# A change to a kernel

A Trainium2 kernel in Tile for eight cores. Each change is traced through the code before it is run; then its result is given, and at the end why.

## The inputs

From the reference program:

~~~python
D_MODEL = 1024
BATCH = 1
SEQ = 512
DEPTH = 2
N_MIXERS = 2
N_SSD_LAYERS = (DEPTH + 1) // 2
N_DSA_LAYERS = DEPTH // 2
EPS = 1e-6
SSD_EXPAND = 2
SSD_D_INNER = SSD_EXPAND * D_MODEL
SSD_HEAD_DIM = 64
SSD_HEADS = SSD_D_INNER // SSD_HEAD_DIM
SSD_GROUPS = 8
SSD_HEADS_PER_GROUP = SSD_HEADS // SSD_GROUPS
SSD_STATE = 128
SSD_CONV = 4
SSD_CHUNK = 128
SSD_GN = SSD_GROUPS * SSD_STATE
SSD_CONV_DIM = SSD_D_INNER + 2 * SSD_GN
SSD_PROJ = SSD_D_INNER + SSD_CONV_DIM + SSD_HEADS
ATT_HEADS = 16
ATT_KV_HEADS = 4
ATT_Q_PER_KV = ATT_HEADS // ATT_KV_HEADS
ATT_HEAD_DIM = 64
IDX_HEADS = 8
IDX_HEAD_DIM = 64
TOPK_MAX = 256
Q_BLOCK = 128
DSA_Q_END = ATT_HEADS * ATT_HEAD_DIM
DSA_K_END = DSA_Q_END + ATT_KV_HEADS * ATT_HEAD_DIM
DSA_V_END = DSA_K_END + ATT_KV_HEADS * ATT_HEAD_DIM
DSA_QI_END = DSA_V_END + IDX_HEADS * IDX_HEAD_DIM
DSA_KI_END = DSA_QI_END + IDX_HEAD_DIM
DSA_PROJ = DSA_KI_END + IDX_HEADS
MOE_GROUPS = 4
MOE_EXPERTS_PER_GROUP = 4
MOE_TOPK = 2
~~~

The reference program's inputs, by name, type and shape, before any split over the cores:

~~~text
x: bfloat16 [1, 512, 1024]
c: bfloat16 [1, 1024]
ada_w: bfloat16 [2, 1024, 6144]
ada_b: bfloat16 [2, 6144]
norm_mix: bfloat16 [2, 1024]
norm_ffn: bfloat16 [2, 1024]
ssd_w_in: bfloat16 [1, 1024, 6176]
ssd_conv_w: bfloat16 [1, 4, 4096]
ssd_conv_b: bfloat16 [1, 4096]
ssd_dt_bias: bfloat16 [1, 32]
ssd_a_log: bfloat16 [1, 32]
ssd_d: bfloat16 [1, 32]
ssd_norm: bfloat16 [1, 2048]
ssd_w_out: bfloat16 [1, 2048, 1024]
dsa_w_in: bfloat16 [1, 1024, 2120]
dsa_q_norm: bfloat16 [1, 64]
dsa_k_norm: bfloat16 [1, 64]
dsa_w_out: bfloat16 [1, 1024, 1024]
moe_w_group: bfloat16 [2, 1024, 4]
moe_b_group: bfloat16 [2, 4]
moe_w_expert: bfloat16 [2, 1024, 16]
moe_b_expert: bfloat16 [2, 16]
moe_w1: bfloat16 [2, 16, 1024, 256]
moe_w3: bfloat16 [2, 16, 1024, 256]
moe_w2: bfloat16 [2, 16, 256, 1024]
~~~

## The kernel

This version passes the check below. Parts that the changes do not touch are left out, as marked.

~~~python
import concourse.bass as bass
from concourse import mybir
from concourse.masks import make_identity
F32 = mybir.dt.float32
BF = mybir.dt.bfloat16
F16 = mybir.dt.float16
FR = mybir.dt.float32r
I32 = mybir.dt.int32
AF = mybir.ActivationFunctionType
ALU = mybir.AluOpType
AX = mybir.AxisListType
ET = mybir.EngineType
G8 = [list(range(8))]
EPS = 1e-6
NEG = -1e30
def input_shard_spec():
    e8 = ("core_a", "core_b", "hbm")
    return {
        "ada_w": (None, None, e8),
        "ada_b": (None, e8),
        "moe_w1": (None, e8, None, None),
        "moe_w3": (None, e8, None, None),
        "moe_w2": (None, e8, None, None),
    }
def kernel(tc, ins, outs):
    nc = tc.nc
    V, S, PE, GP, SY = nc.vector, nc.scalar, nc.tensor, nc.gpsimd, nc.sync
    out = outs[0]
    pid = nc.partition_id()
    def mm(o, l, r, start, stop, **kw):
        PE.matmul(o, l, r, start=start, stop=stop, **kw)
    def bc(cc, d, s, p, q):
        kind, p = p
        return cc.remote_dma_broadcast_einops(d, s, remote_sem=cc.sems[q], sizes={"a": 16} if "(c a)" in p else None, **{kind: p})
    def gather(dst, src, pat):
        with tc.collective(replica_groups=G8, shared_outs=[d for d in dst], sems=1) as cc:
            tot = 0
            for d, s, p in zip(dst, src, pat):
                tot += bc(cc, d, s, p, 0)
            cc.wait_inc(cc.sems[0], tot, acquire=[d for d in dst])
    from contextlib import ExitStack
    with ExitStack() as es:
        cst = es.enter_context(tc.sbuf_pool(name="cst", bufs=1))
        ps = es.enter_context(tc.psum_pool(name="ps", bufs=8))
        def bank(shape, dt=F32):
            return ps.tile(shape, dt, name="bank", tag="bank")
        identf = cst.tile([128, 128], F32, name="identf")
        identb = cst.tile([128, 128], BF, name="identb")
        make_identity(nc, identb[:])
        io = cst.tile([128, 624], I32, name="io")
        GP.iota(io[:], pattern=[[1, 624]], base=-112, channel_multiplier=0)
        pc = cst.tile([128, 1], I32, name="pc")
        GP.iota(pc[:], pattern=[[0, 1]], base=0, channel_multiplier=1)
        make_identity(nc, identf[:])
        epsc = cst.tile([128, 1], F32, name="epsc")
        V.memset(epsc[:], EPS)
        ones = cst.tile([128, 128], F32, name="ones")
        V.memset(ones[:], 1.0)
        blk = cst.tile([128, 128], F32, name="blk")
        V.memset(blk[:], 0.0)
        V.memset(blk[0:64, 0:64], 1.0)
        V.memset(blk[64:128, 64:128], 1.0)
        onek = cst.tile([1, 128], BF, name="onek")
        V.memset(onek[:], 1.0)
        oner = cst.tile([1, 64], BF, name="oner")
        V.memset(oner[:], 1.0)
        sel = cst.tile([4, 512], F32, name="sel")
        GP.memset(sel[:], 1.0)
        GP.affine_select(out=sel[:], in_=sel[:], pattern=[[1, 512]], compare_op=ALU.is_ge, fill=0.0, base=0, channel_multiplier=-128)
        GP.affine_select(out=sel[:], in_=sel[:], pattern=[[-1, 512]], compare_op=ALU.is_ge, fill=0.0, base=127, channel_multiplier=128)
        ntri = cst.tile([128, 4, 128], BF, name="ntri")
        GP.memset(ntri[:], 0.0)
        GP.affine_select(out=ntri[:], in_=ntri[:], pattern=[[0, 4], [1, 128]], compare_op=ALU.is_ge, fill=NEG, base=0, channel_multiplier=-1)
        dsel = cst.tile([128, 128], F32, name="dsel")
        V.tensor_add(dsel[:, 0:64], identf[:, 0:64], identf[:, 64:128])
        V.tensor_copy(dsel[:, 64:128], dsel[:, 0:64])
        maskb = cst.tile([128, 512], F32, name="maskb")
        x0T = cst.tile([128, 8, 64], F32, name="x0T")
        x1T = cst.tile([128, 8, 64], F32, name="x1T")
        modA = [cst.tile([128, 8, 6], F32, name=f"modA{i}") for i in range(2)]
        vT = cst.tile([128, 52], F32, name="vT")
        aM = [cst.tile([128, 8], F32, name=f"aM{i}") for i in range(4)]
        wr = [cst.tile([128, 8, 20], BF, name=f"wr{i}") for i in range(2)]
        br = [cst.tile([1, 20], BF, name=f"br{i}") for i in range(2)]
        qn = cst.tile([128, 2], F32, name="qn")
        hsq = cst.tile([128, 8, 64], F32, name="hsq")
        xa = cst.tile([128, 8, 64], F32, name="xa")
        aS = cst.tile([128, 8, 64], F32, name="aS")
        sr = cst.tile([128, 4, 64], F32, name="sr")
        hx = cst.tile([128, 2, 8, 64], F16, name="hx")
        rbias = [cst.tile([64, 20], F32, name=f"rbias{n}") for n in range(2)]
        scol = cst.tile([64, 4], F32, name="scol")
        wb = [cst.tile([128, 8], F32, name=f"wb{n}") for n in range(2)]
        shb = [cst.tile([128, 8, 2], BF, name=f"shb{n}") for n in range(3)]
        selc = cst.tile([2, 256], FR, name="selc")
        dum = cst.tile([128, 1], F32, name="dum")
        wp = es.enter_context(tc.sbuf_pool(name="wp", bufs=1))
        w1 = wp.tile([128, 2, 8, 256], BF, name="w1")
        w3 = wp.tile([128, 2, 8, 256], BF, name="w3")
        w2 = wp.tile([128, 2, 2, 1024], BF, name="w2")
        def load_w13(i, e):
            SY.dma_start(out=w1[:, e], in_=ins["moe_w1"][i, e].rearrange("(k p) f -> p k f", p=128))
            SY.dma_start(out=w3[:, e], in_=ins["moe_w3"][i, e].rearrange("(k p) f -> p k f", p=128))
        def load_w2(i):
            for e in range(2):
                SY.dma_start(out=w2[:, e], in_=ins["moe_w2"][i, e].rearrange("(f p) d -> p f d", p=128))
        def mod(i, j):
            return modA[i][:].rearrange("p r j -> p (r j)")[:, 8 * j:8 * j + 8]
        def rsqrt(y, v, n):
            S.activation(y, v, AF.Sqrt, bias=epsc[0:y.shape[0], :], scale=1.0 / n)
            V.reciprocal(y, y)
        pAg = tc.sbuf_pool(name="pA", bufs=1)
        pA = pAg.__enter__()
        t = lambda shape, dt, name, **k: pA.tile(shape, dt, name=name, **k)
        vrow = t([52, 128], BF, "vrow")
        x_sb = t([128, 4, 1024], BF, "x_sb", tag="xsb")
        xv = ins["x"][0].rearrange("(c p) d -> p c d", p=128)
        S.activation(dum[:], epsc[:], AF.Silu)
        S.dma_start(out=vrow[0:8, :], in_=ins["c"][0].rearrange("(k p) -> k p", p=128))
        for h in range(2):
            SY.dma_start(out=x_sb[:, 2 * h:2 * h + 2], in_=xv[:, 2 * h:2 * h + 2])
        adaw = [cst.tile([128, 8, 768], BF, name=f"adaw{i}", tag="adaw") for i in range(2)]
        S.dma_start(out=vrow[40:52, :], in_=ins["ada_b"].rearrange("i (j p) -> (i j) p", p=128))
        S.dma_start(out=vrow[8:24, :], in_=ins["norm_mix"].rearrange("i (k p) -> (i k) p", p=128))
        S.dma_start(out=vrow[24:40, :], in_=ins["norm_ffn"].rearrange("i (k p) -> (i k) p", p=128))
        wib = t([128, 8, 772], BF, "wib", tag="wout")
        win = ins["ssd_w_in"][0].rearrange("(k p) n -> p k n", p=128)
        def load_ada(i):
            for h in range(4):
                SY.dma_start(out=adaw[i][:, 2 * h:2 * h + 2], in_=ins["ada_w"][i].rearrange("(k p) n -> p k n", p=128)[:, 2 * h:2 * h + 2])
        load_ada(0)
        def load_bc(h):
            k = slice(4 * h, 4 * h + 4)
            SY.dma_start(out=wib[:, k, 512:640], in_=win[:, k, bass.ds(pid * 128 + 4096, 128)])
            SY.dma_start(out=wib[:, k, 640:768], in_=win[:, k, bass.ds(pid * 128 + 5120, 128)])
        SY.dma_start(out=wib[:, :, 768:772], in_=win[:, :, bass.ds(pid * 4 + 6144, 4)])
        load_bc(0)
        crow = t([20, 128], BF, "crow")
        nrow = t([1, 256], BF, "nrow")
        def load_conv():
            cw, cbs = ins["ssd_conv_w"][0], ins["ssd_conv_b"]
            SY.dma_start(out=crow[0:4, :], in_=cw[:, bass.ds(pid * 256, 128)])
            SY.dma_start(out=crow[4:8, :], in_=cw[:, bass.ds(pid * 256 + 128, 128)])
            SY.dma_start(out=crow[8:12, :], in_=cw[:, bass.ds(pid * 128 + 2048, 128)])
            SY.dma_start(out=crow[12:16, :], in_=cw[:, bass.ds(pid * 128 + 3072, 128)])
            SY.dma_start(out=crow[16:18, :], in_=cbs[0, bass.ds(pid * 256, 256)].rearrange("(b p) -> b p", p=128))
            SY.dma_start(out=crow[18:19, :], in_=cbs[0:1, bass.ds(pid * 128 + 2048, 128)])
            SY.dma_start(out=crow[19:20, :], in_=cbs[0:1, bass.ds(pid * 128 + 3072, 128)])
            SY.dma_start(out=nrow[:], in_=ins["ssd_norm"][0:1, bass.ds(pid * 256, 256)])
        load_conv()
        h4 = t([4, 3], BF, "h4")
        for q, nm in enumerate(["ssd_dt_bias", "ssd_a_log", "ssd_d"]):
            SY.dma_start(out=h4[:, q:q + 1], in_=ins[nm][0, bass.ds(pid * 4, 4)].rearrange("(t c) -> t c", c=1))
        mloc = [cst.tile([128, 6], F32, name=f"mloc{i}") for i in range(2)]
        wi = cst.tile([128, 8, 772], FR, name="wi", tag="wi")
        xo = t([64, 1024], BF, "xo")
        def load_rest():
            V.tensor_copy(wib[0:1, 0, 0:2], mloc[0][0:1, 0:2])
            V.tensor_copy(wib[0:1, 0, 256:258], mloc[0][0:1, 0:2])
            for c0 in (512, 640):
                V.tensor_copy(wib[0:1, 4, c0:c0 + 2], mloc[0][0:1, 0:2])
            load_bc(1)
            SY.dma_start(out=wib[:, :, 256:512], in_=win[:, :, bass.ds(pid * 256 + 2048, 256)])
            SY.dma_start(out=wib[:, :, 0:256], in_=win[:, :, bass.ds(pid * 256, 256)])
            for c in range(4):
                SY.dma_start(out=xo[16 * c:16 * c + 16, :], in_=ins["x"][0, bass.ds(pid * 16 + 128 * c, 16), :])
            load_ada(1)
            for i in range(2):
                SY.dma_start(out=wr[i][:, :, 0:4], in_=ins["moe_w_group"][i].rearrange("(k p) n -> p k n", p=128))
                SY.dma_start(out=wr[i][:, :, 4:20], in_=ins["moe_w_expert"][i].rearrange("(k p) n -> p k n", p=128))
                SY.dma_start(out=br[i][:, 0:4], in_=ins["moe_b_group"][i:i + 1, :])
                SY.dma_start(out=br[i][:, 4:20], in_=ins["moe_b_expert"][i:i + 1, :])
            for b in range(2):
                SY.dma_start(out=qnb[64 * b:64 * b + 64, 0:1], in_=ins["dsa_q_norm"][0].rearrange("(t c) -> t c", c=1))
                SY.dma_start(out=qnb[64 * b:64 * b + 64, 1:2], in_=ins["dsa_k_norm"][0].rearrange("(t c) -> t c", c=1))
        qnb = cst.tile([128, 2], BF, name="qnb")
        def warm(n, l, r):
            p = bank([128, 512])
            for _ in range(n):
                mm(p[0:l.shape[1], 0:r.shape[1]], l, r, True, True)
        msg = tc.manual_schedule(engines={ET.PE, ET.DVE, ET.Activation, ET.Pool, ET.SP})
        msg.__enter__()
        tp = bank([128, 512], BF)
        ss = t([128, 4], F32, "ss")
        rs = t([128, 4], F32, "rs")
        junks = t([128, 2, 1024], BF, "junks", tag="Xd")
        cond = t([128, 8], F32, "cond")
        chl = t([128, 8, 2], BF, "chl")
        def xstat(c):
            junk = junks[:, c % 2]
            if c % 2:
                V.tensor_tensor_reduce(junk, x_sb[:, c, :], x_sb[:, c, :], 1.0, 0.0, ALU.mult, ALU.add, ss[:, c:c + 1])
            else:
                S.activation(junk, x_sb[:, c, :], AF.Square, accum_out=ss[:, c:c + 1])
        xstat(0)
        xstat(1)
        PE.transpose(tp[:, 0:8], vrow[0:8, :], identb[0:8, 0:8])
        S.activation(cond[:], tp[:, 0:8], AF.Silu)
        S.activation(dum[:], epsc[:], AF.Sqrt)
# ... lines 200 to 203 left out
        rsqrt(rs[:], ss[:], 1024)
        dg = t([128, 4, 128], F32, "dg", tag="prev")
        for c in range(4):
            V.tensor_scalar(dg[:, c], identf[:], rs[:, c:c + 1], None, ALU.mult)
        S.activation(dum[:], epsc[:], AF.Exp)
        tps = [bank([128, 2, 512], BF) for k in range(4)]
        for c in range(4):
            for k in range(8):
                PE.transpose(tps[k // 2][:, k % 2, 128 * c:128 * c + 128], x_sb[:, c, 128 * k:128 * k + 128], identb[:])
        rbp = bank([128, 512])
        def ada_mm(i, h, p):
            for j in range(6):
                for k in range(2 * h, 2 * h + 2):
                    mm(p[:, j, h, :], adaw[i][:, k, 128 * j:128 * j + 128], chl[:, k, :], k % 2 == 0, k % 2 == 1)
        def ada_send(i, p):
            V.tensor_reduce(mloc[i][:], p[:].rearrange("p j h q -> p j (h q)"), axis=AX.X, op=ALU.add)
            V.tensor_add(mloc[i][:], mloc[i][:], vT[:, 40 + 6 * i:46 + 6 * i])
            gather([modA[i][:]], [mloc[i][:]], [("repeat", "R p f -> S p R f")])
        def ada_fin(i):
            V.scalar_tensor_tensor(aM[2 * i][:], mod(i, 1), 1.0, vT[:, 8 + 8 * i:16 + 8 * i], ALU.add, ALU.mult)
            V.scalar_tensor_tensor(aM[2 * i + 1][:], mod(i, 4), 1.0, vT[:, 24 + 8 * i:32 + 8 * i], ALU.add, ALU.mult)
        tp = bank([128, 512], BF)
        PE.transpose(tp[:, 0:52], vrow[:], identb[0:52, 0:52])
        warm(1, identb[:], x_sb[:, 3, 0:512])
        for c in range(4):
            mm(rbp[:, 128 * c:128 * c + 128], ones[:], dg[:, c], True, True)
        rb = t([128, 512], F32, "rb", tag="BT")
        V.tensor_copy(rb[:], rbp[:])
        V.tensor_copy(vT[:], tp[:, 0:52])
        pad = bank([128, 6, 4, 2])
        ada_mm(0, 0, pad)
        ada_mm(0, 1, pad)
        ada_mm(0, 2, pad)
        ada_mm(0, 3, pad)
        hh = cst.tile([128, 8, 512], FR, name="hh", tag="hh")
        xr = [t([128, 4, 512], F32, f"xr{q}", tag=f"xr{q}") for q in range(2)]
        def xmul(k):
            V.tensor_mul(xr[k // 2][:, 2 * (k % 2):2 * (k % 2) + 2, :], tps[k][:], rb[:].unsqueeze(1).to_broadcast([128, 2, 512]))
        def hmul(k, eng):
            if eng is V:
                V.tensor_scalar(hh[:, k, :], xr[k // 4][:, k % 4, :], aM[0][:, k:k + 1], mod(0, 0)[:, k:k + 1], ALU.mult, ALU.add)
            else:
                S.activation(hh[:, k, :], xr[k // 4][:, k % 4, :], AF.Identity, bias=mod(0, 0)[:, k:k + 1], scale=aM[0][:, k:k + 1])
        ada_send(0, pad)
        GP.tensor_copy(wi[:, :, 768:772], wib[:, :, 768:772])
        GP.tensor_copy(wi[:, 0:4, 512:640], wib[:, 0:4, 512:640])
        GP.tensor_copy(wi[:, 0:4, 640:768], wib[:, 0:4, 640:768])
        load_rest()
        wout = t([128, 16, 1024], BF, "wout", tag="wout")
        warm(6, identb[:], x_sb[:, 3, 0:512])
        xmul(0)
        ada_fin(0)
        hmul(0, S)
        h4f = t([4, 3], F32, "h4f")
        V.tensor_copy(h4f[:], h4[:])
        hmul(1, S)
        xmul(1)
        hmul(2, S)
        nA = t([4, 1], F32, "nA")
        S.activation(nA[:], h4f[:, 1:2], AF.Exp)
        S.activation(dum[0:4, :], h4f[:, 0:1], AF.Softplus)
        hmul(3, V)
# ... lines 266 to 268 left out
        dd4 = t([4, 4], F32, "dd4")
        V.tensor_scalar(dd4[:], identf[0:4, 0:4], h4f[:, 2:3], None, ALU.mult)
        xmul(3)
        hmul(6, V)
# ... lines 273 to 278 left out
        for q in range(4):
            SY.dma_start(out=wout[:, 4 * q:4 * q + 4], in_=ins["ssd_w_out"][0].rearrange("(k p) n -> p k n", p=128)[:, 4 * q:4 * q + 4])
        load_w13(0, 0)
        def split_sh(n, i, j):
            V.tensor_copy(shb[n][:, :, 0], mod(i, j))
            V.tensor_sub(shb[n][:, :, 1], mod(i, j), shb[n][:, :, 0])
        def router_bias(i):
            p = bank([64, 64])
            for k in range(8):
                mm(p[0:2, 0:20], shb[2 * i][:, k, :], wr[i][:, k, :], k == 0, k == 7)
            row = cst.tile([2, 20], F32, name="row")
            V.tensor_copy(row[:], p[0:2, 0:20])
            p2 = bank([64, 20])
            mm(p2[:], ones[0:2, 0:64], row[:], True, False)
            mm(p2[:], oner[:], br[i][:], False, True)
            V.tensor_copy(rbias[i][:], p2[:])
        def scale_col():
            p = bank([64, 1])
            mm(p[:], sr[0:1, 1], ones[0:1, 0:1], True, True)
            V.tensor_copy(scol[:, 0:1], p[:])
        def shift_bias(i, e):
            wbp = bank([128, 4, 2])
            for f in range(2):
                for q, w in enumerate((w1, w3)):
                    for k in range(8):
                        mm(wbp[:, 2 * f + q, :], w[:, e, k, 128 * f:128 * f + 128], shb[2 * i][:, k, :], k == 0, k == 7)
            V.tensor_reduce(wb[i][:, 4 * e:4 * e + 4], wbp[:], axis=AX.X, op=ALU.add)
        tpc = bank([128, 512], BF)
        dk = bank([128, 512])
        tcp = dk[:, 8:56].rearrange("p (a c j) -> p a c j", a=3, c=4)
        def projs(cols, hook=None):
            out = [bank([128, 512]) for _ in cols]
            for k in range(8):
                for p, (c0, w) in zip(out, cols):
                    mm(p[0:w, :], wi[:, k, c0:c0 + w], hh[:, k, :], k == 0, k == 7)
                if hook and k == 3:
                    hook()
            return out
        def small():
            PE.transpose(tpc[:, 0:20], crow[:], identb[0:20, 0:20])
            mm(dk[:, 256:512], onek[:], nrow[:], True, True)
            mm(dk[:, 0:4], ones[0:4, :], dd4[:], True, True)
        pdt, pB_, pC_ = projs([(768, 4), (512, 128), (640, 128)], small)
        cT = t([128, 20], F32, "cT")
        V.tensor_copy(cT[:], tpc[:, 0:20])
        selr = t([36, 512], FR, "selr")
        Ahl = t([36, 512], FR, "Ahl")
        for z in (selr, Ahl):
            V.tensor_scalar(z[0:36, :], x_sb[0:36, 0, 0:512], 0.0, None, ALU.mult)
        V.tensor_copy(selr[0:4, :], sel[:])
        V.tensor_copy(selr[32:36, :], sel[:])
        zer = t([128, 4], F32, "zer")
        V.memset(zer[:], 0.0)
        us = [t([128, 516], FR, f"u{q}") for q in range(4)]
        for u in us:
            V.tensor_copy(u[:, 0:3], zer[:, 0:3])
        dgc = t([128, 16, 128], FR, "dgc", tag="xsb")
        def taps(tt):
            for j in range(4):
                V.tensor_scalar(dgc[:, 4 * tt + j, :], identf[:], cT[:, 4 * tt + j:4 * tt + j + 1], None, ALU.mult)
        taps(2)
        taps(3)
        (px0,) = projs([(256, 128)])
        (px1,) = projs([(384, 128)])
        dtT = t([4, 512], F32, "dtT")
        S.activation(dtT[:], pdt[0:4, :], AF.Softplus, bias=h4f[:, 0:1])
        dA = t([4, 512], F32, "dA")
        V.tensor_scalar(dA[:], dtT[:], nA[:, 0:1], -1.0, ALU.mult, ALU.mult)
        S.copy(us[2][:, 3:515], pB_[:])
        S.copy(us[3][:, 3:515], pC_[:])
        S.activation(dum[0:4, :], h4f[:, 0:1], AF.Exp)
        S.copy(us[0][:, 3:515], px0[:])
        Acs = t([4, 512], F32, "Acs")
        for c in range(4):
            V.tensor_tensor_scan(Acs[:, 128 * c:128 * c + 128], ones[0:4, :], dA[:, 128 * c:128 * c + 128], 0.0, ALU.mult, ALU.add)
        V.tensor_copy(Ahl[0:4, :], Acs[:])
        Re = t([4, 4, 4], F32, "Re")
        V.tensor_mul(Re[:], identf[0:4, 0:4].unsqueeze(1).to_broadcast([4, 4, 4]), Acs[:, 127:512:128].unsqueeze(2).to_broadcast([4, 4, 4]))
        V.tensor_sub(Ahl[32:36, :], Acs[:], Ahl[0:4, :])
        taps(0)
        for c in range(4):
            PE.transpose(tcp[:, 0, c, :], dtT[:, 128 * c:128 * c + 128], identf[0:4, 0:4])
            PE.transpose(tcp[:, 1, c, :], Acs[:, 128 * c:128 * c + 128], identf[0:4, 0:4])
        mm(dk[:, 40:56], ones[0:4, :], Re[:].rearrange("p c j -> p (c j)"), True, True)
        cols = t([128, 4, 4], F32, "cols")
        ncol = t([128, 4, 4], F32, "ncol")
        ce = t([128, 3, 4, 4], F32, "ce")
        V.tensor_scalar(ncol[:], tcp[:, 1], -1.0, None, ALU.mult)
        V.tensor_copy(cols[:], tcp[:, 0])
        V.tensor_copy(ce[:, 0], tcp[:, 2])
        V.tensor_add(ce[:, 1], ce[:, 0], ncol[:])
        V.tensor_copy(ce[:, 2], tcp[:, 1])
        chd, decE, eA = ce[:, 0], ce[:, 1], ce[:, 2]
        V.tensor_copy(us[1][:, 3:515], px1[:])
        taps(1)
        Dm = t([128, 4, 4, 128], F32, "Dm", tag="xr1")
        dp = [None] * 4
        def dsum(j):
            dp[j] = bank([128, 512])
            mm(dp[j][:], selr[:, 128 * j:128 * j + 128], Ahl[:], True, False)
            mm(dp[j][:], identb[:], ntri[:].rearrange("p c l -> p (c l)"), False, True)
        def decay(j):
            for c in range(4):
                S.activation(Dm[:, c, j, :], dp[j][:, 128 * c:128 * c + 128], AF.Exp, bias=ncol[:, c, j:j + 1])
        def conv(tt, u):
            p = bank([128, 512])
            for j in range(4):
                mm(p[:], dgc[:, 4 * tt + j, :], u[:, j:j + 512], j == 0, j == 3)
            return p
        for j in range(4):
            dsum(j)
        pv = [None] * 4
        S.activation(ce[:], ce[:], AF.Exp)
        for j in range(4):
            decay(j)
        pv[2] = conv(2, us[2])
        pv[3] = conv(3, us[3])
        def zproj(p, c):
            for k in range(8):
                mm(p[:, c % 2, :], hh[:, k, 128 * c:128 * c + 128], wi[:, k, 0:256], k == 0, k == 7)
        zp = [bank([128, 2, 256])]
        zproj(zp[0], 0)
        pv[0] = conv(0, us[0])
        pv[1] = conv(1, us[1])
        zproj(zp[0], 1)
        dtE = t([128, 3, 4], F32, "dtE")
        V.tensor_mul(dtE[:], cols[:, 0:3], decE[:, 0:3])
        V.tensor_scalar(sr[:, 0].rearrange("p (c a) -> p c a", c=4), rb[:].rearrange("p (c t) -> p c t", c=4)[:, :, bass.ds(pid * 16, 16)], 1.0, None, ALU.min)
        V.reciprocal(sr[:, 1], sr[:, 0])
        V.tensor_copy(selc[:], sel[0:2, 0:256])
        GP.tensor_mul(aS[:], aM[1][:].unsqueeze(2).to_broadcast([128, 8, 64]), sr[:, 0].unsqueeze(1).to_broadcast([128, 8, 64]))
        nwb = t([128, 256], F32, "nwb", tag="dA")
        V.tensor_copy(nwb[:], dk[:, 256:512])
        dskip = t([128, 4], F32, "dskip")
        V.tensor_copy(dskip[:], dk[:, 0:4])
        split_sh(0, 0, 3)
        iof = t([128, 1024], F32, "iof", tag="Xe")
        V.tensor_copy(iof[:, 0:624], io[:])
        pf = t([128, 4], F32, "pf")
        V.tensor_copy(pf[:, 0:1], pc[:])
        V.tensor_scalar(pf[:, 1:2], pf[:, 0:1], 64.0, -64.0, ALU.is_ge, ALU.mult)
        V.tensor_add(pf[:, 0:1], pf[:, 0:1], pf[:, 1:2])
        V.tensor_copy(pf[:, 2:3], pf[:, 0:1])
        for m in range(1, 4):
            V.tensor_scalar(pf[:, 1:2], pf[:, 0:1], 16.0 * m, 112.0, ALU.is_ge, ALU.mult)
            V.tensor_add(pf[:, 2:3], pf[:, 2:3], pf[:, 1:2])
        V.tensor_scalar(iof[:, 0:624], iof[:, 0:624], pf[:, 2:3], NEG, ALU.is_gt, ALU.mult)
        V.tensor_copy(maskb[:], iof[:, bass.ds(112 - pid * 16, 512)])
        BT = t([128, 512], F32, "BT", tag="BT")
        CT = t([128, 512], F32, "CT")
        xs = t([128, 2, 512], F32, "xs")
        szt = t([128, 4, 256], F32, "szt")
        S.activation(dum[0:4, :], h4f[:, 0:1], AF.Silu)
        for tt, o in ((2, BT[:]), (3, CT[:]), (0, xs[:, 0, :]), (1, xs[:, 1, :])):
            S.activation(o, pv[tt][:], AF.Silu, bias=cT[:, 16 + tt:17 + tt])
        def zsilu(p, cp):
            S.activation(szt[:, 2 * cp:2 * cp + 2, :], p[:], AF.Silu)
        bp = bank([128, 4, 128])
        for c in range(4):
            PE.transpose(bp[:, c, :], BT[:, 128 * c:128 * c + 128], identf[:])
        cb = bank([128, 4, 128])
        for c in range(4):
            mm(cb[:, c, :], BT[:, 128 * c:128 * c + 128], CT[:, 128 * c:128 * c + 128], True, True)
        Bt = t([128, 4, 128], F32, "Bt", tag="u0")
        V.tensor_copy(Bt[:], bp[:])
        cbs = t([128, 4, 128], F32, "cbs", tag="u1")
        xp = [bank([128, 2, 4, 64]) for _ in range(2)]
        for c in range(4):
            for q in range(2):
                PE.transpose(xp[c // 2][:, c % 2, 2 * q:2 * q + 2, :].rearrange("p j d -> p (j d)"), xs[:, q, 128 * c:128 * c + 128], identf[:])
        S.copy(cbs[:], cb[:])
        zsilu(zp[0], 0)
        def dmul(j):
            if j < 2:
                V.tensor_mul(Dm[:, :, j, :], Dm[:, :, j, :], cb[:])
            else:
                GP.tensor_mul(Dm[:, :, j, :], Dm[:, :, j, :], cbs[:])
        Xd = t([128, 4, 4, 64], F32, "Xd", tag="Xd")
        Xe = t([128, 4, 4, 64], F32, "Xe", tag="Xe")
        XD = t([128, 8, 4, 64], F32, "XD", tag="xr0")
        dmul(2)
        dmul(3)
        dmul(0)
        for c0, n in ((0, 2), (2, 1)):
            V.tensor_mul(Xe[:, c0:c0 + n], xp[c0 // 2][:, 0:n], dtE[:, c0:c0 + n, :].unsqueeze(3).to_broadcast([128, n, 4, 64]))
        def xdt(cp):
            r = slice(2 * cp, 2 * cp + 2)
            V.tensor_mul(Xd[:, r], xp[cp][:], cols[:, r, :].unsqueeze(3).to_broadcast([128, 2, 4, 64]))
        for cp in range(2):
            for j in range(4):
                S.activation(XD[:, 2 * cp:2 * cp + 2, j, :], xp[cp][:, :, j, :], AF.Copy, scale=dskip[:, j:j + 1])
        zp.append(bank([128, 2, 256]))
        zproj(zp[1], 2)
        prev = t([128, 4, 4, 64], F32, "prev", tag="prev")
        y2 = t([128, 4, 256], F32, "y2", tag="xsb")
        yb = [None] * 4
        spv = [None] * 3
        def states(c):
            if c != 1:
                spv[c] = bank([128, 2, 4, 64])
            else:
                spv[1] = spv[0]
            mm(spv[c][:, c % 2].rearrange("p j d -> p (j d)"), Bt[:, c, :], Xe[:, c].rearrange("p j d -> p (j d)"), True, True)
        def carry(c):
            if c == 0:
                V.tensor_copy(prev[:, 1], spv[0][:, 0])
            else:
                for j in range(4):
                    V.scalar_tensor_tensor(prev[:, c + 1, j], prev[:, c, j], chd[:, c, j:j + 1], spv[c][:, c % 2, j], ALU.mult, ALU.add)
        def ydiag(c):
            yb[c] = yb[c] or bank([128, 2, 256])
            for j in range(4):
                mm(yb[c][:, 0, 64 * j:64 * j + 64], Dm[:, c, j, :], Xd[:, c, j, :], True, True)
        def yoff(c):
            yb[c] = bank([128, 2, 256])
            mm(yb[c][:, 1, :], CT[:, 128 * c:128 * c + 128], prev[:, c].rearrange("p j d -> p (j d)"), True, True)
        def yscale(c):
            o = XD[:, 4 + c]
            for j in range(4):
                S.activation(o[:, j, :], yb[c][:, 1, 64 * j:64 * j + 64], AF.Copy, scale=eA[:, c, j:j + 1])
            GP.tensor_add(XD[:, c], XD[:, c], o)
        yTb = [None] * 2
        ysend = [t([128, 8, 2, 2, 32], BF, f"ysend{f}", tag=f"u{2 + f}") for f in range(2)]
        def yA(c):
            V.tensor_add(y2[:, c], yb[c][:, 0, :], XD[:, c].rearrange("p j d -> p (j d)"))
            V.tensor_mul(y2[:, c], y2[:, c], szt[:, c])
        def ySq(c):
            S.activation(szt[:, c], y2[:, c], AF.Square, accum_out=ss[:, c:c + 1])
            S.activation(rs[:, c:c + 1], ss[:, c:c + 1], AF.Sqrt, bias=epsc[:], scale=1.0 / 256)
        def yB(c):
            V.reciprocal(rs[:, c:c + 1], rs[:, c:c + 1])
            V.scalar_tensor_tensor(y2[:, c], y2[:, c], rs[:, c:c + 1], nwb[:], ALU.mult, ALU.mult)
            if c % 2 == 0:
                yTb[c // 2] = bank([128, 2, 2, 128])
            for q in range(2):
                PE.transpose(yTb[c // 2][:, c % 2, q, :], y2[:, c, 128 * q:128 * q + 128], identf[:])
        def yC(f):
            yq = yTb[f][:].rearrange("p c q (s a) -> p q s c a", s=8)
            o = ysend[f][:].rearrange("p s q h (c a) -> p q h s c a", c=2)
            for q in range(2):
                S.copy(o[:, q, 0], yq[:, q])
            for q in range(2):
                V.tensor_sub(o[:, q, 1], yq[:, q], o[:, q, 0])
        xdt(0)
        for c in range(3):
            states(c)
        carry(0)
        xdt(1)
        dmul(1)
        zproj(zp[1], 3)
        zsilu(zp[1], 1)
        S.activation(dum[:], szt[:, 3, 0:1], AF.Sqrt, scale=0.0)
        carry(1)
        carry(2)
        ydiag(0)
        yoff(1)
        ydiag(1)
        yoff(2)
        yoff(3)
        ydiag(2)
        ydiag(3)
        tp = bank([128, 512], BF)
        for k in range(8):
            PE.transpose(tp[:, 64 * k:64 * k + 64], xo[:, 128 * k:128 * k + 128], identb[0:64, 0:64])
        yA(0)
        yscale(1)
        ySq(0)
        yA(1)
        yB(0)
        yscale(2)
        ySq(1)
        yscale(3)
        yA(2)
        yB(1)
        ySq(2)
        yA(3)
        yC(0)
        ySq(3)
        yB(2)
        yB(3)
        yC(1)
        S.copy(x0T[:].rearrange("p k t -> p (k t)"), tp[:])
        pad = bank([128, 6, 4, 2])
        for h in range(4):
            ada_mm(1, h, pad)
        router_bias(0)
        scale_col()
        shift_bias(0, 0)
        warm(6, identb[:], wout[:, 0, 0:512])
        yrecv = t([128, 2, 8, 2, 2, 32], BF, "yrecv", tag="Xe")
        with tc.collective(replica_groups=G8, shared_outs=[yrecv[:, f] for f in range(2)], sems=2) as cc:
            inc = [bc(cc, yrecv[:, f].rearrange("p r t h i -> p r (t h i)"), ysend[f][:].rearrange("p s t h i -> p s (t h i)"), ("rearrange", "R p S f -> S p R f"), f) for f in range(2)]
            for f in range(2):
                cc.wait_inc(cc.sems[f], inc[f], acquire=[yrecv[:, f]])
        wq = cst.tile([128, 8, 1536], BF, name="wq", tag="wi")
        wix = cst.tile([128, 8, 584], BF, name="wix", tag="adaw")
        wdin = ins["dsa_w_in"][0].rearrange("(k p) n -> p k n", p=128)
        def gate(dst, src):
            V.tensor_copy(dst, src)
        def load_q(q):
            SY.dma_start(out=wq[:, :, 512 * q:512 * q + 512], in_=wdin[:, :, 512 * q:512 * q + 512])
# ... lines 580 to 587 left out
        SY.dma_start(out=wix[:], in_=wdin[:, :, 1536:2120])
        load_q(2)
        def load_dsa(src):
            gate(wq[0:1, 0, 0:2], src)
            gate(wq[0:1, 0, 512:514], src)
            load_q(0)
            load_q(1)
        def load_wo(src):
            wo = cst.tile([128, 8, 1024], BF, name="wo", tag="hh")
            gate(wo[0:1, :, 0], src)
            for b in range(2):
                SY.dma_start(out=wo[:, 4 * b:4 * b + 4], in_=ins["dsa_w_out"][0].rearrange("(k p) n -> p k n", p=128)[:, 4 * b:4 * b + 4])
            return wo
        def resid(pc, po, x, g, xo_):
            sl = slice(2 * pc, 2 * pc + 2)
            for dd in range(2):
                d = 2 * pc + dd
                V.scalar_tensor_tensor(xo_[:, d, :], po[:, dd, :], g[:, d:d + 1], x[:, d, :], ALU.mult, ALU.add)
            V.tensor_mul(hx[:, 0, sl], xo_[:, sl], aS[:, sl])
            S.activation(hsq[:, sl], xo_[:, sl], AF.Square)
        def stat_mm(d, p, c=None, start=False, stop=False):
            mm(p[:], ones[:], hsq[:, d], start, stop)
            if c is not None:
                mm(c[:], hsq[:, d], ones[:, 0:1], start, stop)
        def norm(p):
            S.activation(sr[:, 2], p[:], AF.Sqrt, bias=epsc[:], scale=1.0 / 1024)
            V.reciprocal(sr[:, 2], sr[:, 2])
            V.tensor_mul(sr[:, 3], sr[:, 2], sr[:, 1])
        def scale_next(n):
            V.tensor_scalar(sr[:, 0], sr[:, 2], 1.0, None, ALU.min)
            V.reciprocal(sr[:, 1], sr[:, 0])
            GP.tensor_mul(aS[:], aM[n][:].unsqueeze(2).to_broadcast([128, 8, 64]), sr[:, 0].unsqueeze(1).to_broadcast([128, 8, 64]))
        def router(i, rp, pc):
            for k in (2 * pc, 2 * pc + 1):
                for q in range(2):
                    mm(rp[:], hx[:, q, k, :], wr[i][:, k, :], k == 0 and q == 0, k == 7 and q == 1)
        def proj_out(i, hall, hst, mms, x, g, xo_):
            col = bank([64, 1])
            rp = bank([64, 20])
            with tc.collective(replica_groups=G8, shared_outs=hall, sems=4) as cc:
                inc = []
                for pc in range(4):
# ... lines 630 to 633 left out
                    resid(pc, po, x, g, xo_)
                    sl = slice(2 * pc, 2 * pc + 2)
                    inc.append(bc(cc, hall[pc].rearrange("p r k t -> p r (k t)"), hx[:, 0, sl].rearrange("p k t -> p (k t)"), ("repeat", "R p f -> S p R f"), pc))
                    GP.tensor_mul(xa[:, sl], xo_[:, sl], aS[:, sl])
# ... lines 638 to 640 left out
                for pc in range(4):
                    cc.wait_inc(cc.sems[pc], inc[pc], acquire=[hall[pc]])
            S.activation(dum[:], hsq[:, 7, 0:1], AF.Sqrt, scale=0.0)
            stat_mm(0, hst, col, start=True)
            stat_mm(1, hst, col)
            return col, rp
        ada_send(1, pad)
        hst = bank([128, 64])
        hall = cst.tile([128, 4, 8, 2, 64], F16, name="hallA", tag="hh")
        hall = [hall[:, pc] for pc in range(4)]
        def ssd_out(pc, po):
            for dd in range(2):
                d = 2 * pc + dd
                for k in range(16):
                    for q in range(2):
                        mm(po[:, dd, :], wout[:, k, 128 * d:128 * d + 128], yrecv[:, :, k // 2, k % 2, q, :], k == 0 and q == 0, k == 15 and q == 1)
# ... lines 657 to 663 left out
        t2 = lambda shape, dt, name, **k: pB.tile(shape, dt, name=name, **k)
        def make_h(sh, hl):
            for f in range(2):
                s = slice(4 * f, 4 * f + 4)
                b = sh[:, s].unsqueeze(2).to_broadcast([128, 4, 64])
                V.tensor_mul(xa[:, s], xa[:, s], sr[:, 3].unsqueeze(1).to_broadcast([128, 4, 64]))
                V.tensor_add(hl[:, 0, s, :], xa[:, s], b)
            for f in range(2):
                s = slice(4 * f, 4 * f + 4)
                b = sh[:, s].unsqueeze(2).to_broadcast([128, 4, 64])
                (GP if f else V).tensor_add(xa[:, s], xa[:, s], b)
                (GP if f else V).tensor_sub(hl[:, 1, s, :], xa[:, s], hl[:, 0, s, :])
        PIECES = [[0, 1], [2, 3], [4, 5], [6], [7]]
        EF = [(0, 0), (0, 1), (1, 0), (1, 1)]
# ... lines 678 to 681 left out
            def hidden(n, part):
                e, f = EF[n]
                for q, k in part:
                    mm(pp[n][q][:], (w1, w3)[q][:, e, k, 128 * f:128 * f + 128], hall[k // 2][:, :, k % 2, :], k == 0, k == 7)
            def post1(n):
                t1 = t2([128, 512], F32, "s", tag="s", bufs=4)
                V.tensor_mul(t1[:], pp[n][0][:], rbc[:])
                S.activation(t1[:], t1[:], AF.Silu, bias=wb[i][:, 2 * n:2 * n + 1])
                t1s.append(t1)
            def post3(n):
                V.tensor_mul(t3[:, n], pp[n][1][:], rbc[:])
            def fin(m):
                em, fm = EF[m]
                (V if m % 2 else GP).tensor_mul(t1s[m][:], t1s[m][:], cb[em][:])
                V.scalar_tensor_tensor(hid[:, em, fm, :], t3[:, m], wb[i][:, 2 * m + 1:2 * m + 2], t1s[m][:], ALU.add, ALU.mult)
# ... lines 697 to 802 left out
        def attention_bias():
            kqb = bank([128, 5, 2])
            for b in range(2):
                for k in range(8):
                    mm(kqb[64 * b:64 * b + 64, 0, :], wix[:, k, 512:576], shb[1][:, k, :], k == 0, k == 7)
            for q4 in range(4):
                for k in range(8):
                    mm(kqb[:, 1 + q4, :], wix[:, k, 128 * q4:128 * q4 + 128], shb[1][:, k, :], k == 0, k == 7)
            V.tensor_reduce(bkq[:], kqb[:], axis=AX.X, op=ALU.add)
        def late0(cr):
            load_dsa(cr[0:1, 0, 0:2])
            scale_next(2)
# ... lines 815 to 856 left out
        def pj(o, cols_ap):
            for k in range(8):
                for q in range(2):
                    mm(o, cols_ap(k), hl[:, q, k, :], k == 0 and q == 0, k == 7 and q == 1)
# ... lines 861 to 943 left out
        L = t2([128, 128], F32, "L")
# ... lines 945 to 973 left out
        on = t2([128, 8, 64], BF, "on")
# ... lines 975 to 986 left out
        def att_out(pc, po):
            for dd in range(2):
                d = 2 * pc + dd
                for k in range(8):
                    mm(po[:, dd, :], wo[:, k, 128 * d:128 * d + 128], oT[:, k, :], k == 0, k == 7)
# ... lines 992 to 1009 left out
~~~

## The check

Each version is built for the chip and then run in the instruction-level simulator with its race detector on. The run must end, and the outputs must be finite and agree with the reference within bounds. A version can fail by a data race, a semaphore race, a deadlock, NaN or inf, wrong values, a read of memory that it has not written, or a refusal by the build. The simulator fills memory that was never written with NaN and refuses most reads of bytes that still belong to an earlier tile. Tile gives a tile its slot at its first write; tiles of one tag take their slots in the order in which the code first writes them, while other ready work may be reordered; a deadlock over slots is found when the kernel is built.

## Change 1, to the kernel above

~~~diff
--- before.py
+++ after.py
@@ -68,9 +68,6 @@
         GP.memset(sel[:], 1.0)
         GP.affine_select(out=sel[:], in_=sel[:], pattern=[[1, 512]], compare_op=ALU.is_ge, fill=0.0, base=0, channel_multiplier=-128)
         GP.affine_select(out=sel[:], in_=sel[:], pattern=[[-1, 512]], compare_op=ALU.is_ge, fill=0.0, base=127, channel_multiplier=128)
-        ntri = cst.tile([128, 4, 128], BF, name="ntri")
-        GP.memset(ntri[:], 0.0)
-        GP.affine_select(out=ntri[:], in_=ntri[:], pattern=[[0, 4], [1, 128]], compare_op=ALU.is_ge, fill=NEG, base=0, channel_multiplier=-1)
         dsel = cst.tile([128, 128], F32, name="dsel")
         V.tensor_add(dsel[:, 0:64], identf[:, 0:64], identf[:, 64:128])
         V.tensor_copy(dsel[:, 64:128], dsel[:, 0:64])
@@ -129,6 +126,9 @@
             for h in range(4):
                 SY.dma_start(out=adaw[i][:, 2 * h:2 * h + 2], in_=ins["ada_w"][i].rearrange("(k p) n -> p k n", p=128)[:, 2 * h:2 * h + 2])
         load_ada(0)
+        h4 = t([4, 3], BF, "h4")
+        for q, nm in enumerate(["ssd_dt_bias", "ssd_a_log", "ssd_d"]):
+            SY.dma_start(out=h4[:, q:q + 1], in_=ins[nm][0, bass.ds(pid * 4, 4)].rearrange("(t c) -> t c", c=1))
         def load_bc(h):
             k = slice(4 * h, 4 * h + 4)
             SY.dma_start(out=wib[:, k, 512:640], in_=win[:, k, bass.ds(pid * 128 + 4096, 128)])
@@ -148,9 +148,6 @@
             SY.dma_start(out=crow[19:20, :], in_=cbs[0:1, bass.ds(pid * 128 + 3072, 128)])
             SY.dma_start(out=nrow[:], in_=ins["ssd_norm"][0:1, bass.ds(pid * 256, 256)])
         load_conv()
-        h4 = t([4, 3], BF, "h4")
-        for q, nm in enumerate(["ssd_dt_bias", "ssd_a_log", "ssd_d"]):
-            SY.dma_start(out=h4[:, q:q + 1], in_=ins[nm][0, bass.ds(pid * 4, 4)].rearrange("(t c) -> t c", c=1))
         mloc = [cst.tile([128, 6], F32, name=f"mloc{i}") for i in range(2)]
         wi = cst.tile([128, 8, 772], FR, name="wi", tag="wi")
         xo = t([64, 1024], BF, "xo")
@@ -321,6 +318,11 @@
         pdt, pB_, pC_ = projs([(768, 4), (512, 128), (640, 128)], small)
         cT = t([128, 20], F32, "cT")
         V.tensor_copy(cT[:], tpc[:, 0:20])
+        dgc = t([128, 16, 128], FR, "dgc", tag="xsb")
+        def taps(tt):
+            for j in range(4):
+                V.tensor_scalar(dgc[:, 4 * tt + j, :], identf[:], cT[:, 4 * tt + j:4 * tt + j + 1], None, ALU.mult)
+        taps(2)
         selr = t([36, 512], FR, "selr")
         Ahl = t([36, 512], FR, "Ahl")
         for z in (selr, Ahl):
@@ -332,11 +334,6 @@
         us = [t([128, 516], FR, f"u{q}") for q in range(4)]
         for u in us:
             V.tensor_copy(u[:, 0:3], zer[:, 0:3])
-        dgc = t([128, 16, 128], FR, "dgc", tag="xsb")
-        def taps(tt):
-            for j in range(4):
-                V.tensor_scalar(dgc[:, 4 * tt + j, :], identf[:], cT[:, 4 * tt + j:4 * tt + j + 1], None, ALU.mult)
-        taps(2)
         taps(3)
         (px0,) = projs([(256, 128)])
         (px1,) = projs([(384, 128)])
@@ -348,6 +345,7 @@
         S.copy(us[3][:, 3:515], pC_[:])
         S.activation(dum[0:4, :], h4f[:, 0:1], AF.Exp)
         S.copy(us[0][:, 3:515], px0[:])
+        S.copy(us[1][:, 3:515], px1[:])
         Acs = t([4, 512], F32, "Acs")
         for c in range(4):
             V.tensor_tensor_scan(Acs[:, 128 * c:128 * c + 128], ones[0:4, :], dA[:, 128 * c:128 * c + 128], 0.0, ALU.mult, ALU.add)
@@ -356,6 +354,7 @@
         V.tensor_mul(Re[:], identf[0:4, 0:4].unsqueeze(1).to_broadcast([4, 4, 4]), Acs[:, 127:512:128].unsqueeze(2).to_broadcast([4, 4, 4]))
         V.tensor_sub(Ahl[32:36, :], Acs[:], Ahl[0:4, :])
         taps(0)
+        taps(1)
         for c in range(4):
             PE.transpose(tcp[:, 0, c, :], dtT[:, 128 * c:128 * c + 128], identf[0:4, 0:4])
             PE.transpose(tcp[:, 1, c, :], Acs[:, 128 * c:128 * c + 128], identf[0:4, 0:4])
@@ -369,17 +368,16 @@
         V.tensor_add(ce[:, 1], ce[:, 0], ncol[:])
         V.tensor_copy(ce[:, 2], tcp[:, 1])
         chd, decE, eA = ce[:, 0], ce[:, 1], ce[:, 2]
-        V.tensor_copy(us[1][:, 3:515], px1[:])
-        taps(1)
         Dm = t([128, 4, 4, 128], F32, "Dm", tag="xr1")
         dp = [None] * 4
         def dsum(j):
             dp[j] = bank([128, 512])
-            mm(dp[j][:], selr[:, 128 * j:128 * j + 128], Ahl[:], True, False)
-            mm(dp[j][:], identb[:], ntri[:].rearrange("p c l -> p (c l)"), False, True)
+            mm(dp[j][:], selr[:, 128 * j:128 * j + 128], Ahl[:], True, True)
         def decay(j):
-            for c in range(4):
-                S.activation(Dm[:, c, j, :], dp[j][:, 128 * c:128 * c + 128], AF.Exp, bias=ncol[:, c, j:j + 1])
+            d = Dm[:, :, j, :]
+            V.tensor_add(d, dp[j][:].rearrange("p (c l) -> p c l", c=4), ncol[:, :, j:j + 1].to_broadcast([128, 4, 128]))
+            S.activation(d, d, AF.Exp)
+            GP.affine_select(out=d, in_=d, pattern=[[0, 4], [1, 128]], compare_op=ALU.is_ge, fill=0.0, base=0, channel_multiplier=-1)
         def conv(tt, u):
             p = bank([128, 512])
             for j in range(4):
@@ -391,16 +389,11 @@
         S.activation(ce[:], ce[:], AF.Exp)
         for j in range(4):
             decay(j)
-        pv[2] = conv(2, us[2])
-        pv[3] = conv(3, us[3])
+        for tt in (2, 3, 0, 1):
+            pv[tt] = conv(tt, us[tt])
         def zproj(p, c):
             for k in range(8):
                 mm(p[:, c % 2, :], hh[:, k, 128 * c:128 * c + 128], wi[:, k, 0:256], k == 0, k == 7)
-        zp = [bank([128, 2, 256])]
-        zproj(zp[0], 0)
-        pv[0] = conv(0, us[0])
-        pv[1] = conv(1, us[1])
-        zproj(zp[0], 1)
         dtE = t([128, 3, 4], F32, "dtE")
         V.tensor_mul(dtE[:], cols[:, 0:3], decE[:, 0:3])
         V.tensor_scalar(sr[:, 0].rearrange("p (c a) -> p c a", c=4), rb[:].rearrange("p (c t) -> p c t", c=4)[:, :, bass.ds(pid * 16, 16)], 1.0, None, ALU.min)
@@ -447,31 +440,33 @@
             for q in range(2):
                 PE.transpose(xp[c // 2][:, c % 2, 2 * q:2 * q + 2, :].rearrange("p j d -> p (j d)"), xs[:, q, 128 * c:128 * c + 128], identf[:])
         S.copy(cbs[:], cb[:])
+        xT = t([128, 4, 4, 64], F32, "xT", tag="selr2")
+        for cp in range(2):
+            S.copy(xT[:, 2 * cp:2 * cp + 2], xp[cp][:])
+        zp = [bank([128, 2, 256])]
+        zproj(zp[0], 0)
+        zproj(zp[0], 1)
         zsilu(zp[0], 0)
         def dmul(j):
-            if j < 2:
-                V.tensor_mul(Dm[:, :, j, :], Dm[:, :, j, :], cb[:])
-            else:
-                GP.tensor_mul(Dm[:, :, j, :], Dm[:, :, j, :], cbs[:])
+            (V if j < 2 else GP).tensor_mul(Dm[:, :, j, :], Dm[:, :, j, :], cbs[:])
         Xd = t([128, 4, 4, 64], F32, "Xd", tag="Xd")
         Xe = t([128, 4, 4, 64], F32, "Xe", tag="Xe")
         XD = t([128, 8, 4, 64], F32, "XD", tag="xr0")
         dmul(2)
         dmul(3)
-        dmul(0)
         for c0, n in ((0, 2), (2, 1)):
-            V.tensor_mul(Xe[:, c0:c0 + n], xp[c0 // 2][:, 0:n], dtE[:, c0:c0 + n, :].unsqueeze(3).to_broadcast([128, n, 4, 64]))
+            V.tensor_mul(Xe[:, c0:c0 + n], xT[:, c0:c0 + n], dtE[:, c0:c0 + n, :].unsqueeze(3).to_broadcast([128, n, 4, 64]))
         def xdt(cp):
             r = slice(2 * cp, 2 * cp + 2)
-            V.tensor_mul(Xd[:, r], xp[cp][:], cols[:, r, :].unsqueeze(3).to_broadcast([128, 2, 4, 64]))
+            V.tensor_mul(Xd[:, r], xT[:, r], cols[:, r, :].unsqueeze(3).to_broadcast([128, 2, 4, 64]))
         for cp in range(2):
-            for j in range(4):
-                S.activation(XD[:, 2 * cp:2 * cp + 2, j, :], xp[cp][:, :, j, :], AF.Copy, scale=dskip[:, j:j + 1])
+            r = slice(2 * cp, 2 * cp + 2)
+            GP.tensor_mul(XD[:, r], xT[:, r], dskip[:].unsqueeze(1).unsqueeze(3).to_broadcast([128, 2, 4, 64]))
         zp.append(bank([128, 2, 256]))
         zproj(zp[1], 2)
         prev = t([128, 4, 4, 64], F32, "prev", tag="prev")
         y2 = t([128, 4, 256], F32, "y2", tag="xsb")
-        yb = [None] * 4
+        yb, yo = [None] * 4, [None] * 4
         spv = [None] * 3
         def states(c):
             if c != 1:
@@ -486,21 +481,21 @@
                 for j in range(4):
                     V.scalar_tensor_tensor(prev[:, c + 1, j], prev[:, c, j], chd[:, c, j:j + 1], spv[c][:, c % 2, j], ALU.mult, ALU.add)
         def ydiag(c):
-            yb[c] = yb[c] or bank([128, 2, 256])
+            yb[c] = bank([128, 256])
             for j in range(4):
-                mm(yb[c][:, 0, 64 * j:64 * j + 64], Dm[:, c, j, :], Xd[:, c, j, :], True, True)
+                mm(yb[c][:, 64 * j:64 * j + 64], Dm[:, c, j, :], Xd[:, c, j, :], True, True)
         def yoff(c):
-            yb[c] = bank([128, 2, 256])
-            mm(yb[c][:, 1, :], CT[:, 128 * c:128 * c + 128], prev[:, c].rearrange("p j d -> p (j d)"), True, True)
+            yo[c] = bank([128, 256])
+            mm(yo[c][:], CT[:, 128 * c:128 * c + 128], prev[:, c].rearrange("p j d -> p (j d)"), True, True)
         def yscale(c):
             o = XD[:, 4 + c]
             for j in range(4):
-                S.activation(o[:, j, :], yb[c][:, 1, 64 * j:64 * j + 64], AF.Copy, scale=eA[:, c, j:j + 1])
+                S.activation(o[:, j, :], yo[c][:, 64 * j:64 * j + 64], AF.Copy, scale=eA[:, c, j:j + 1])
             GP.tensor_add(XD[:, c], XD[:, c], o)
         yTb = [None] * 2
         ysend = [t([128, 8, 2, 2, 32], BF, f"ysend{f}", tag=f"u{2 + f}") for f in range(2)]
         def yA(c):
-            V.tensor_add(y2[:, c], yb[c][:, 0, :], XD[:, c].rearrange("p j d -> p (j d)"))
+            V.tensor_add(y2[:, c], yb[c][:], XD[:, c].rearrange("p j d -> p (j d)"))
             V.tensor_mul(y2[:, c], y2[:, c], szt[:, c])
         def ySq(c):
             S.activation(szt[:, c], y2[:, c], AF.Square, accum_out=ss[:, c:c + 1])
@@ -522,8 +517,9 @@
         xdt(0)
         for c in range(3):
             states(c)
+        xdt(1)
+        dmul(0)
         carry(0)
-        xdt(1)
         dmul(1)
         zproj(zp[1], 3)
         zsilu(zp[1], 1)
@@ -537,6 +533,9 @@
         yoff(3)
         ydiag(2)
         ydiag(3)
+        pad = bank([128, 6, 4, 2])
+        for h in range(4):
+            ada_mm(1, h, pad)
         tp = bank([128, 512], BF)
         for k in range(8):
             PE.transpose(tp[:, 64 * k:64 * k + 64], xo[:, 128 * k:128 * k + 128], identb[0:64, 0:64])
@@ -552,19 +551,16 @@
         yB(1)
         ySq(2)
         yA(3)
+        router_bias(0)
+        scale_col()
+        shift_bias(0, 0)
+        yB(2)
         yC(0)
         ySq(3)
-        yB(2)
         yB(3)
         yC(1)
         S.copy(x0T[:].rearrange("p k t -> p (k t)"), tp[:])
-        pad = bank([128, 6, 4, 2])
-        for h in range(4):
-            ada_mm(1, h, pad)
-        router_bias(0)
-        scale_col()
-        shift_bias(0, 0)
-        warm(6, identb[:], wout[:, 0, 0:512])
+        warm(8, identb[:], wout[:, 0, 0:512])
         yrecv = t([128, 2, 8, 2, 2, 32], BF, "yrecv", tag="Xe")
         with tc.collective(replica_groups=G8, shared_outs=[yrecv[:, f] for f in range(2)], sems=2) as cc:
             inc = [bc(cc, yrecv[:, f].rearrange("p r t h i -> p r (t h i)"), ysend[f][:].rearrange("p s t h i -> p s (t h i)"), ("rearrange", "R p S f -> S p R f"), f) for f in range(2)]
~~~

### Trace

1. Hunks in order.
 - `ntri` is removed (1024 B in `cst`, plus its two Pool instructions).
 - The `h4` loads move ahead of `load_bc` on the SP queue.
 - `dgc` (tag `xsb`) and `taps(2)` move up, directly after the `cT` copy.
 - The `us[1]` copy goes from `V` to `S`, and `taps(1)` moves up behind `taps(0)`.
 - `dsum` becomes one matmul. `decay` becomes a `V` add, an `S` Exp and a Pool `affine_select`.
 - The convs run together, and `zp[0]` moves after the `xp` transposes.
 - New `xT` (tag `selr2`, 4096 B). `Xe`, `Xd` and `XD` read it instead of `xp`, and `dmul` uses `cbs` throughout.
 - `yb` splits into the banks `yb` and `yo`.
 - `dmul(0)`, `xdt(1)` and `carry(0)` are reordered.
 - `pad`/`ada_mm(1)` and `router_bias`, `scale_col`, `shift_bias` move up, and `warm` goes from 6 to 8.

2. `ntri`: its only printed reader was the second matmul of `dsum`, which goes too. The remaining matmul has `True, True`, so the group of one opens and closes itself.

3. `h4`: three small loads move earlier on SP. The tile is fresh and its reader is `V.tensor_copy(h4f[:], h4[:])`, much later. Nothing arises.

4. `dgc` and `taps(2)`. Which tile holds tag `xsb` at that point? It is `x_sb = t([128, 4, 1024], BF, "x_sb", tag="xsb")`, 8192 B, in pool `pA` with `bufs=1`. `dgc` is 16 × 128 × 4 = 8192 B under the same tag, so there is one slot for both.
 The first write of `dgc` is `taps(2)`, j = 0: `V.tensor_scalar(dgc[:, 8, :], ...)`. It needs the slot, and the slot is free only when every accessor of `x_sb` is done.
 Are there accessors of `x_sb` after that line? The hunk keeps `for z in (selr, Ahl):`, and the body between the hunks is unchanged: `V.tensor_scalar(z[0:36, :], x_sb[0:36, 0, 0:512], 0.0, None, ALU.mult)`. Both trips (z = `selr`, then z = `Ahl`) read `x_sb`, and both now come after `taps(2)`.
 The old code had them before `dgc`, so the release of `x_sb` preceded the first write of `dgc`.

5. Could the reads be scheduled ahead of `taps(2)`? Both are Vector instructions. Long before, the kernel enters `msg = tc.manual_schedule(engines={ET.PE, ET.DVE, ...})`, and `msg.__enter__()` is printed before `xstat(0)`. No exit is printed before this place, though some lines between are left out. With the DVE in that set, its order is the order of the code.
 By hand, the Vector order is: `cT` copy; `taps(2)` j = 0, waiting for the release of `x_sb`; j = 1 to 3; the zeroing of `selr`, which reads `x_sb`; the zeroing of `Ahl`, which reads `x_sb`. The release depends on the last two, and they stand behind the instruction that waits for the release. This is a cycle over a slot, independent of timing.
 If Tile handed over the slot regardless, the reads would meet bytes of a later tile; but a slot is given only after release, so the cycle comes first.

6. `us[1]` on ScalarE: the copy reads PSUM `px1` and writes columns 3 to 514 of `u1`. Columns 0 to 2 come from `zer`. This frees `px1`, and `conv(1, us[1])` follows it.

7. `decay`: `V.tensor_add` takes one PSUM input (`dp[j]`) and one SBUF input (`ncol`), which is legal. Pool touches only `Dm` in SBUF, also legal. The select keeps l − s ≥ 0, the same triangle as `ntri`.
 Above the diagonal, Exp sees positive exponents of up to 127 summed steps, so inf in between is possible. The select then replaces those elements with 0.0. The size of `dA` cannot be read from the code, so this stays open as a secondary risk.

8. Banks around the convs: `dk`, then `dp0` to `dp3`, make 5. The convs take three free banks and then a released `dp`. `bp`, `cb`, `xp` and `zp[0]` follow as the `pv` banks go through Silu and as `S.copy(xT)` frees both `xp`. No consumer stands behind a matmul that waits for it.

9. Banks at the end: `yb0, yo1, yb1, yo2, yo3, yb2, yb3` are seven and `pad` is the eighth. `tp` then needs one release, which `yA(0)` gives without needing `tp`. The first `yTb` gets the bank of `yo1` or `yb1` after `yscale(1)` and `yA(1)`. `router_bias` needs two more; `yscale(2)`, `yscale(3)` and `yA(2)`, `yA(3)` precede it on their engines. No cycle.

10. `xT`: written by `S.copy` in both halves (c = 0, 1 and 2, 3) before `Xe`, `Xd` and `XD` read it. The Pool product for `XD` reads `xT` and `dskip`, both SBUF.
 Space in bytes, rounded to 32 per tile: `cst` about 79,200; `wp` 24,576; `pA` about 104,448 + 4,096. The sum is about 212,320 against about 208 KiB. It fits by a few hundred bytes as printed, but tiles in left-out lines could matter, so this is open too.

11. `dmul(0)` now comes after `xdt(1)`, ahead of its reader `ydiag(0)`; `carry(0)` precedes `yoff(1)`. `ada_mm(1)` reads `adaw[1]`, loaded in `load_rest`. These hold.

12. Weighing: the slot cycle of steps 4 and 5 is certain on every schedule that keeps the code's Vector order, and the build would meet it before any simulation. The possible inf and the narrow space are only possibilities. The forecast is a deadlock over the slot of tag `xsb`, between `taps(2)` and the zeroing of `selr` and `Ahl`.

Verdict before the run: it deadlocks (chance of passing: 6 in 100).

### Result

The version deadlocked.

~~~text
concourse.bass_interp.DeadlockException: Deadlock detected!
Tile dgc_454 (needed by I-455, InstTensorScalarPtr from kernel.py::324) is waiting for a slot of tag 'xsb' of pool 'pA' (bufs=1); all of that tag's slots are held by x_sb_180.
If the tiles on a line above must be live at the same time, raise bufs= for their tag or give some of them another tag.
Core 0, ins I-456, InstTensorScalarPtr from kernel.py::324 deadlocked waiting for instruction I-455, InstTensorScalarPtr from kernel.py::324 to start in instruction I-456
Core 0, ins I-457, InstTensorScalarPtr from kernel.py::324 deadlocked waiting for instruction I-456, InstTensorScalarPtr from kernel.py::324 to start in instruction I-457
Core 0, ins I-461, InstTensorScalarPtr from kernel.py::329 deadlocked waiting for instruction I-458, InstTensorScalarPtr from kernel.py::324 to start in instruction I-461
Core 0, ins I-462, InstTensorScalarPtr from kernel.py::329 deadlocked waiting for instruction I-461, InstTensorScalarPtr from kernel.py::329 to start in instruction I-462
Core 0, ins I-463, InstTensorCopy from kernel.py::330 deadlocked waiting for instruction I-461, InstTensorScalarPtr from kernel.py::329 to complete in instruction I-463
Core 0, ins I-463, InstTensorCopy from kernel.py::330 deadlocked waiting for instruction I-462, InstTensorScalarPtr from kernel.py::329 to start in instruction I-463
Core 0, ins I-464, InstTensorCopy from kernel.py::331 deadlocked waiting for instruction I-461, InstTensorScalarPtr from kernel.py::329 to complete in instruction I-464
Core 0, ins I-464, InstTensorCopy from kernel.py::331 deadlocked waiting for instruction I-463, InstTensorCopy from kernel.py::330 to start in instruction I-464
Core 0, ins I-466, InstMemset from kernels/tile_own_5
~~~

## Trying a fix

Steps 4 and 5 found this fault. `dgc_454`, needed by I-455 at line 324, waits for tag 'xsb' of `pA`, held by `x_sb_180`; its last readers I-461 and I-462, at line 329, queue behind. `taps(2)` need only follow them. The message is cut after I-466.

~~~diff
--- before.py
+++ after.py
@@ -323,9 +323,9 @@
             for j in range(4):
                 V.tensor_scalar(dgc[:, 4 * tt + j, :], identf[:], cT[:, 4 * tt + j:4 * tt + j + 1], None, ALU.mult)
-        taps(2)
         selr = t([36, 512], FR, "selr")
         Ahl = t([36, 512], FR, "Ahl")
         for z in (selr, Ahl):
             V.tensor_scalar(z[0:36, :], x_sb[0:36, 0, 0:512], 0.0, None, ALU.mult)
+        taps(2)
         V.tensor_copy(selr[0:4, :], sel[:])
         V.tensor_copy(selr[32:36, :], sel[:])
~~~

Both readers of `x_sb` now precede the first write of `dgc`, so the slot is released first, and `taps(2)` still stands ahead of the copies into `selr`. No tile is added. Hidden faults remain possible: the printed tiles leave about 500 bytes for those in left-out lines, and Exp above the diagonal may reach inf before `affine_select` replaces it. The bank order shows no cycle, so a pass is likelier than not. Chance of passing: 80 in 100.

The patched version produced NaN or inf.

~~~text
concourse.bass_interp.WorkerFailure: Worker process crashed during simulation: 2 (exit code 1), 3 (exit code 1), 6 (exit code 1)
Worker 2 raised bass_rust.NonfiniteError: dt.float32@Dm_540_set:[[2048, 128], [512, 4], [1, 128]]_acted has 15468 nonfinite elements, 23.602294921875%
(The other workers' errors are in this exception's `raised`, and on stderr.)
~~~

### A second try, on top of the first

The slot fault is gone; the inf risk of step 7, hidden by it, now shows. Worker 2 reports 15468 nonfinite elements in `Dm_540`: 23.6 percent of 128 × 4 × 128 = 65536, one `d` after `S.activation(d, d, AF.Exp)`. The element at partition s, column l holds Acs[l] - Acs[s], and `dA` is negative, so it is positive for l < s, which is 32512 elements of one `d`; past about 88 float32 Exp overflows. Removing `ntri` set this off: NEG used to be added before Exp, while `affine_select` now acts after it. A repair must bound the exponent before Exp. Kept elements, l >= s, have exponents at or below zero but for rounding, so a minimum with 0.0 in `decay` leaves them and keeps the new path. The exponents in `ce` are never positive.

~~~diff
--- before.py
+++ after.py
@@ -377,4 +377,5 @@
             d = Dm[:, :, j, :]
             V.tensor_add(d, dp[j][:].rearrange("p (c l) -> p c l", c=4), ncol[:, :, j:j + 1].to_broadcast([128, 4, 128]))
+            V.tensor_scalar(d, d, 0.0, None, ALU.min)
             S.activation(d, d, AF.Exp)
             GP.affine_select(out=d, in_=d, pattern=[[0, 4], [1, 128]], compare_op=ALU.is_ge, fill=0.0, base=0, channel_multiplier=-1)
~~~

Every exponent reaching Exp is now at most 0, so each result lies near or below 1 and `affine_select` still zeroes the part above the diagonal. The clamp works in place in `Dm` on Vector, between the add and Exp, and takes no bank or slot. Left open are a later fault that the crash hid, such as a race or wrong values. The simulation ran past the build, so the space total evidently fits. Chance of passing: 88 in 100.

The patched version passed the check.

The pass bears out the slot order and the overflow on the check's data; the patched version was not run on a chip. The patch cures both faults and keeps nearly all of the change. It gives up a little: `taps(2)` follows the two zeroings, and each `decay` has one more Vector instruction. Adding `NEG` in PSUM again through `ntri` would also bound the exponent, but undoes that hunk. No hunk was tested alone.

## Why change 1 failed

By the check's text a tile gets its slot at its first write, and with `bufs=1` the earlier tile of the tag must be released first. `tc.manual_schedule` with `ET.DVE` keeps the Vector engine in code order, so a read that stands behind the waiting write cannot release the slot. In the starting kernel the loop `for z in (selr, Ahl):` stood before `dgc`, which protected it.

The second fault has another rule: a mask that follows Exp does not stop Exp from writing inf, and the simulator refused the nonfinite elements although `affine_select` with `fill=0.0` would have replaced them. What protected these lines before was `NEG`, added in PSUM by the second matmul of `dsum`, ahead of Exp.

On a chip. The build stops while the instructions are being ordered, so no program exists and nothing reaches a chip.

The trace in hindsight. The forecast was right about the deadlock. Step 5 decided it, resting on step 4's list of `x_sb` readers. Step 5 leaned on left-out lines for the absence of an exit from the manual schedule; the message's I-461 waiting for I-458 supports it. Step 10's doubt about space is settled by the pass: the repair adds no tile, so the whole fits. Step 7's possible inf was real: the deadlock hid it, the run after the first try showed it, and step 12 weighed it only as a possibility. The patched version does not have it, because the exponent is held at or below 0 before Exp. Step 9's count of banks fits the pass as well.

To carry over. When the first write of a tile is moved earlier under a tag with one buffer, list every remaining accessor of the tag's previous tile, and check that none has to wait for that write, be it by standing behind it in code order on an engine with a manual schedule or through work that does. When a mask is moved from before Exp to after it, check that the exponents it used to cover stay small enough, or bound them first.
